# Reordering the tensor engine's step list (latent, key and merge transposes), moving the PE's constants wait, and deferring the last tile's branch C query norm on the vector engine

A Trainium2 kernel in raw Bass, reviewed for correctness before it was run.

## The reference

~~~python
import jax, jax.numpy as jnp
from jax import lax
import numpy as np
D_MODEL = 1024
BATCH = 1
SEQ = 128
DEPTH = 2
DEC_BATCH = 1
DEC_SEQ = 512
PAST_LEN = 256
GRID_W = 64
EPS = 1e-6
ROPE_THETA = 10000.0
BLOCK = 128
N_BRANCH = 3
A_HEADS = 8
A_NOPE = 64
A_ROPE = 32
A_QK = A_NOPE + A_ROPE
A_V = 64
Q_LORA = 384
KV_LORA = 256
B_GROUPS = 8
B_WIDTH = 512
B_CHUNK = 128
C_HEADS = 8
C_KV_HEADS = 2
C_GROUP = C_HEADS // C_KV_HEADS
C_HEAD_DIM = 64
WINDOW = 128
P_HEADS = 8
N_KEYS = 128
N_EXPERTS = N_KEYS * N_KEYS
P_QDIM = 256
P_TOPK = 16
TOKEN_BLOCK = 128
IN_SIZES = (Q_LORA, KV_LORA, A_ROPE, 2 * B_WIDTH, C_HEADS * C_HEAD_DIM,
            C_KV_HEADS * C_HEAD_DIM, C_KV_HEADS * C_HEAD_DIM, N_BRANCH * D_MODEL)
IN_DIM = sum(IN_SIZES)
IN_OFFSETS = tuple(sum(IN_SIZES[:i + 1]) for i in range(len(IN_SIZES) - 1))
kernel_name = 'hybrid_diffusion_prefix_trunk_step'
def rmsnorm(x, g):
    xf = x.astype(jnp.float32)
    y = xf * lax.rsqrt(jnp.mean(xf * xf, axis=-1, keepdims=True) + EPS)
    return (y * g.astype(jnp.float32)).astype(x.dtype)
def axial_rope(n_tokens, dim):
    rows = n_tokens // GRID_W
    row = jnp.repeat(jnp.arange(rows, dtype=jnp.float32), GRID_W)
    col = jnp.tile(jnp.arange(GRID_W, dtype=jnp.float32), rows)
    quarter = dim // 4
    inv_freq = ROPE_THETA ** (-jnp.arange(quarter, dtype=jnp.float32) / quarter)
    ang = jnp.concatenate([row[:, None] * inv_freq, col[:, None] * inv_freq], axis=-1)
    return jnp.cos(ang), jnp.sin(ang)
def apply_rope(x, cos, sin):
    half = x.shape[-1] // 2
    shape = (x.shape[1],) + (1,) * (x.ndim - 3) + (half,)
    c, s = cos.reshape(shape), sin.reshape(shape)
    x1, x2 = x[..., :half], x[..., half:]
    return jnp.concatenate([x1 * c - x2 * s, x2 * c + x1 * s], axis=-1).astype(x.dtype)
def softmax_with_sink(s, sink):
    m = jnp.maximum(jnp.max(s, axis=-1, keepdims=True), sink)
    e = jnp.exp(s - m)
    return e / (jnp.sum(e, axis=-1, keepdims=True) + jnp.exp(sink - m))
def dense_attention(q, k, v, sink=None):
    b, sq, hk, g, d = q.shape
    scale = d ** -0.5
    qb = jnp.moveaxis(q.reshape(b, sq // BLOCK, BLOCK, hk, g, d), 1, 0)
    def attend(q_blk):
        s = jnp.einsum('bqhgd,bkhd->bhgqk', q_blk, k).astype(jnp.float32) * scale
        if sink is None:
            p = jax.nn.softmax(s, axis=-1)
        else:
            p = softmax_with_sink(s, sink.astype(jnp.float32)[None, :, :, None, None])
        return jnp.einsum('bhgqk,bkhd->bqhgd', p.astype(v.dtype), v)
    o = lax.map(attend, qb)
    return jnp.moveaxis(o, 0, 1).reshape(b, sq, hk, g, v.shape[-1])
def windowed_attention(q, k, v, k_ctx, v_ctx, sink):
    b, s, hk, g, d = q.shape
    nb = s // BLOCK
    scale = d ** -0.5
    qb = q.reshape(b, nb, BLOCK, hk, g, d)
    def bands(t):
        tp = jnp.pad(t, ((0, 0), (BLOCK, BLOCK), (0, 0), (0, 0)))
        blk = tp.reshape(b, nb + 2, BLOCK, hk, t.shape[-1])
        return jnp.concatenate([blk[:, :-2], blk[:, 1:-1], blk[:, 2:]], axis=2)
    kb, vb = bands(k), bands(v)
    s_loc = jnp.einsum('bnqhgd,bnkhd->bnhgqk', qb, kb).astype(jnp.float32) * scale
    qpos = jnp.arange(nb)[:, None] * BLOCK + jnp.arange(BLOCK)[None, :]
    kpos = jnp.arange(nb)[:, None] * BLOCK - BLOCK + jnp.arange(3 * BLOCK)[None, :]
    valid = ((jnp.abs(qpos[:, :, None] - kpos[:, None, :]) <= WINDOW)
             & (kpos >= 0)[:, None, :] & (kpos < s)[:, None, :])
    s_loc = jnp.where(valid[None, :, None, None], s_loc, jnp.finfo(jnp.float32).min)
    s_ctx = jnp.einsum('bnqhgd,blhd->bnhgql', qb, k_ctx).astype(jnp.float32) * scale
    p = softmax_with_sink(jnp.concatenate([s_loc, s_ctx], axis=-1),
                          sink.astype(jnp.float32)[None, None, :, :, None, None])
    p = p.astype(v.dtype)
    o = (jnp.einsum('bnhgqk,bnkhd->bnqhgd', p[..., :3 * BLOCK], vb)
         + jnp.einsum('bnhgql,blhd->bnqhgd', p[..., 3 * BLOCK:], v_ctx))
    return o.reshape(b, s, hk, g, d)
def mla_keys_values(ckv_n, krope, w_ukv, g_k):
    b, s, _ = ckv_n.shape
    kv = (ckv_n @ w_ukv).reshape(b, s, A_HEADS, A_NOPE + A_V)
    k_nope, v = kv[..., :A_NOPE], kv[..., A_NOPE:]
    k_rope = jnp.broadcast_to(krope[:, :, None, :], (b, s, A_HEADS, A_ROPE))
    return rmsnorm(jnp.concatenate([k_nope, k_rope], axis=-1), g_k), v
def rope_tail(x, cos, sin):
    return jnp.concatenate([x[..., :A_NOPE], apply_rope(x[..., A_NOPE:], cos, sin)], axis=-1)
def chunk_mlp(z, g_v, w_s, b_s):
    z = jax.nn.gelu(z)
    u, v = z[..., :B_WIDTH], z[..., B_WIDTH:]
    v = rmsnorm(v, g_v)
    b, s, _ = v.shape
    vc = v.reshape(b, s // B_CHUNK, B_CHUNK, B_GROUPS, B_WIDTH // B_GROUPS)
    vm = jnp.einsum('gpq,bnqgc->bnpgc', w_s, vc) + b_s.T[None, None, :, :, None]
    return u * vm.reshape(b, s, B_WIDTH)
def peer(h, w_pq, keys, u_tab, v_tab):
    b, s, d = h.shape
    hb_all = h.reshape(-1, TOKEN_BLOCK, d)
    def one(hb):
        t = hb.shape[0]
        q = (hb @ w_pq).reshape(t, P_HEADS, 2, P_QDIM // 2)
        sc = jnp.einsum('thpd,hpkd->thpk', q, keys).astype(jnp.float32)
        sv, si = lax.top_k(sc, P_TOPK)
        cand = (sv[:, :, 0, :, None] + sv[:, :, 1, None, :]).reshape(t, P_HEADS, P_TOPK * P_TOPK)
        cidx = (si[:, :, 0, :, None] * N_KEYS + si[:, :, 1, None, :]).reshape(t, P_HEADS, P_TOPK * P_TOPK)
        cv, ci = lax.top_k(cand, P_TOPK)
        eidx = jnp.take_along_axis(cidx, ci, axis=-1)
        gate = jax.nn.softmax(cv, axis=-1)
        act = jax.nn.gelu(jnp.einsum('thkd,td->thk', u_tab[eidx], hb).astype(jnp.float32))
        return jnp.einsum('thk,thkd->td', (gate * act).astype(hb.dtype), v_tab[eidx])
    return lax.map(one, hb_all).reshape(b, s, d)
def branches(h, lw, rope, ctx_cache):
    b, s, _ = h.shape
    cq, ckv, krope, zb, qc, kc, vc, gate_logits = jnp.split(h @ lw['w_in'], IN_OFFSETS, axis=-1)
    ckv = rmsnorm(ckv, lw['g_kv_lora'])
    qa = rmsnorm((rmsnorm(cq, lw['g_q_lora']) @ lw['w_uq']).reshape(b, s, A_HEADS, A_QK), lw['g_qk_a_q'])
    ka, va = mla_keys_values(ckv, krope, lw['w_ukv'], lw['g_qk_a_k'])
    qc = rmsnorm(qc.reshape(b, s, C_KV_HEADS, C_GROUP, C_HEAD_DIM), lw['g_qk_c_q'])
    kc = rmsnorm(kc.reshape(b, s, C_KV_HEADS, C_HEAD_DIM), lw['g_qk_c_k'])
    vc = vc.reshape(b, s, C_KV_HEADS, C_HEAD_DIM)
    sink = lw['sink_c'].reshape(C_KV_HEADS, C_GROUP)
    if ctx_cache is None:
        oa = dense_attention(qa[:, :, :, None], ka, va)
        oc = dense_attention(qc, kc, vc, sink)
        new_ctx = (ckv, krope, kc, vc)
    else:
        cos_a, sin_a, cos_c, sin_c = rope
        ctx_ckv, ctx_krope, ctx_k, ctx_v = ctx_cache
        ka_ctx, va_ctx = mla_keys_values(ctx_ckv, ctx_krope, lw['w_ukv'], lw['g_qk_a_k'])
        qa = rope_tail(qa, cos_a, sin_a)
        ka = rope_tail(ka, cos_a, sin_a)
        oa = dense_attention(qa[:, :, :, None], jnp.concatenate([ka, ka_ctx], axis=1),
                             jnp.concatenate([va, va_ctx], axis=1))
        oc = windowed_attention(apply_rope(qc, cos_c, sin_c), apply_rope(kc, cos_c, sin_c), vc,
                                ctx_k, ctx_v, sink)
        new_ctx = None
    ob = chunk_mlp(zb, lw['g_v_b'], lw['w_s_b'], lw['b_s_b'])
    gates = jax.nn.sigmoid(gate_logits.reshape(b, s, N_BRANCH, D_MODEL))
    merged = (gates[:, :, 0] * (oa.reshape(b, s, A_HEADS * A_V) @ lw['w_o_a'])
              + gates[:, :, 1] * (ob @ lw['w_o_b'])
              + gates[:, :, 2] * (oc.reshape(b, s, C_HEADS * C_HEAD_DIM) @ lw['w_o_c']))
    return merged @ lw['w_out'], new_ctx
def layer(x, cond, lw, rope, ctx_cache):
    sh1, sc1, g1, sh2, sc2, g2 = jnp.split(jax.nn.silu(cond) @ lw['w_mod'] + lw['b_mod'], 6, axis=-1)
    h = rmsnorm(x, lw['g_attn_norm']) * (1 + sc1) + sh1
    mix, new_ctx = branches(h, lw, rope, ctx_cache)
    x = x + g1 * mix
    h = rmsnorm(x, lw['g_ffn_norm']) * (1 + sc2) + sh2
    x = x + g2 * peer(h, lw['w_pq'], lw['peer_keys'], lw['peer_u'], lw['peer_v'])
    return x, new_ctx
def setup_inputs(seed: int = 0) -> dict:
    key = jax.random.key(seed)
    keys = jax.random.split(key, 40)
    counter = iter(range(40))
    f32 = jnp.float32
    L, D = DEPTH, D_MODEL
    def nrm(shape, scale=1.0):
        return jax.random.normal(keys[next(counter)], shape, f32) * scale
    def gain(shape):
        return 1.0 + 0.02 * jax.random.normal(keys[next(counter)], shape, f32)
    return {
        'x_prompt': nrm((BATCH, SEQ, D)),
        'x_sample': nrm((DEC_BATCH, DEC_SEQ, D)),
        'c': nrm((DEC_BATCH, D)),
        'cache_mla_ckv': nrm((DEC_BATCH, L, PAST_LEN, KV_LORA)),
        'cache_mla_krope': nrm((DEC_BATCH, L, PAST_LEN, A_ROPE)),
        'cache_swa_k': nrm((DEC_BATCH, L, PAST_LEN, C_KV_HEADS, C_HEAD_DIM)),
        'cache_swa_v': nrm((DEC_BATCH, L, PAST_LEN, C_KV_HEADS, C_HEAD_DIM)),
        'c_ctx': nrm((D,)),
        'w_mod': nrm((L, D, 6 * D), D ** -0.5),
        'b_mod': nrm((L, 6 * D), 0.02),
        'g_attn_norm': gain((L, D)),
        'w_in': nrm((L, D, IN_DIM), D ** -0.5),
        'g_q_lora': gain((L, Q_LORA)),
        'w_uq': nrm((L, Q_LORA, A_HEADS * A_QK), Q_LORA ** -0.5),
        'g_kv_lora': gain((L, KV_LORA)),
        'w_ukv': nrm((L, KV_LORA, A_HEADS * (A_NOPE + A_V)), KV_LORA ** -0.5),
        'g_qk_a_q': gain((L, A_QK)),
        'g_qk_a_k': gain((L, A_QK)),
        'w_o_a': nrm((L, A_HEADS * A_V, D), (A_HEADS * A_V) ** -0.5),
        'g_v_b': gain((L, B_WIDTH)),
        'w_s_b': nrm((L, B_GROUPS, B_CHUNK, B_CHUNK), B_CHUNK ** -0.5),
        'b_s_b': gain((L, B_GROUPS, B_CHUNK)),
        'w_o_b': nrm((L, B_WIDTH, D), B_WIDTH ** -0.5),
        'g_qk_c_q': gain((L, C_HEAD_DIM)),
        'g_qk_c_k': gain((L, C_HEAD_DIM)),
        'sink_c': nrm((L, C_HEADS), 0.5),
        'w_o_c': nrm((L, C_HEADS * C_HEAD_DIM, D), (C_HEADS * C_HEAD_DIM) ** -0.5),
        'w_out': nrm((L, D, D), D ** -0.5),
        'g_ffn_norm': gain((L, D)),
        'w_pq': nrm((L, D, P_HEADS * P_QDIM), D ** -0.5),
        'peer_keys': nrm((L, P_HEADS, 2, N_KEYS, P_QDIM // 2), (P_QDIM // 2) ** -0.5),
        'peer_u': nrm((L, N_EXPERTS, D), D ** -0.5),
        'peer_v': nrm((L, N_EXPERTS, D), P_HEADS ** -0.5),
    }
def reference(x_prompt, x_sample, c, cache_mla_ckv, cache_mla_krope, cache_swa_k, cache_swa_v, c_ctx,
              w_mod, b_mod, g_attn_norm, w_in, g_q_lora, w_uq, g_kv_lora, w_ukv, g_qk_a_q, g_qk_a_k,
              w_o_a, g_v_b, w_s_b, b_s_b, w_o_b, g_qk_c_q, g_qk_c_k, sink_c, w_o_c, w_out, g_ffn_norm,
              w_pq, peer_keys, peer_u, peer_v):
    n_lat = x_sample.shape[1]
    rope = axial_rope(n_lat, A_ROPE) + axial_rope(n_lat, C_HEAD_DIM)
    ctx_cond = c_ctx[None, None, :]
    lat_cond = c[:, None, :]
    y_prompt, y_sample = x_prompt, x_sample
    ckv_list, krope_list, k_list, v_list = [], [], [], []
    for l in range(DEPTH):
        lw = {
            'w_mod': w_mod[l], 'b_mod': b_mod[l], 'g_attn_norm': g_attn_norm[l], 'w_in': w_in[l],
            'g_q_lora': g_q_lora[l], 'w_uq': w_uq[l], 'g_kv_lora': g_kv_lora[l], 'w_ukv': w_ukv[l],
            'g_qk_a_q': g_qk_a_q[l], 'g_qk_a_k': g_qk_a_k[l], 'w_o_a': w_o_a[l], 'g_v_b': g_v_b[l],
            'w_s_b': w_s_b[l], 'b_s_b': b_s_b[l], 'w_o_b': w_o_b[l], 'g_qk_c_q': g_qk_c_q[l],
            'g_qk_c_k': g_qk_c_k[l], 'sink_c': sink_c[l], 'w_o_c': w_o_c[l], 'w_out': w_out[l],
            'g_ffn_norm': g_ffn_norm[l], 'w_pq': w_pq[l], 'peer_keys': peer_keys[l],
            'peer_u': peer_u[l], 'peer_v': peer_v[l],
        }
        y_prompt, (ckv_l, krope_l, k_l, v_l) = layer(y_prompt, ctx_cond, lw, None, None)
        ckv_list.append(ckv_l)
        krope_list.append(krope_l)
        k_list.append(k_l)
        v_list.append(v_l)
        ctx_cache = (cache_mla_ckv[:, l], cache_mla_krope[:, l], cache_swa_k[:, l], cache_swa_v[:, l])
        y_sample, _ = layer(y_sample, lat_cond, lw, rope, ctx_cache)
    new_mla_ckv = jnp.stack(ckv_list, axis=1)
    new_mla_krope = jnp.stack(krope_list, axis=1)
    new_swa_k = jnp.stack(k_list, axis=1)
    new_swa_v = jnp.stack(v_list, axis=1)
    return (y_prompt, y_sample, new_mla_ckv, new_mla_krope, new_swa_k, new_swa_v)
_drawn_inputs = setup_inputs
def setup_inputs(seed=0):
    import zlib
    import numpy as np
    out = dict(_drawn_inputs(seed))
    spreads = {}
    factors = {'cache_mla_krope': 3.046,
     'g_q_lora': 8.0,
     'g_kv_lora': 2.932,
     'g_qk_a_q': 8.0,
     'g_qk_a_k': 8.0,
     'g_v_b': 3.384,
     'b_s_b': 3.232,
     'g_qk_c_q': 8.0,
     'g_qk_c_k': 2.955,
     'sink_c': 55.168,
     'cache_swa_k': 3.11,
     'cache_swa_v': 3.986}
    for name, (base, spread) in spreads.items():
        noise = np.random.default_rng([zlib.crc32(name.encode()), seed]).standard_normal(out[name].shape)
        drawn = base * np.exp(spread * noise) if base else spread * noise
        out[name] = __import__('jax').numpy.asarray(drawn.astype(out[name].dtype))
    for name, factor in factors.items():
        out[name] = (out[name] * factor).astype(out[name].dtype)
    return out
~~~

## The kernel before

This version passed the check below.

Parts that the change does not touch are left out, as marked.

~~~python
from contextlib import ExitStack
import concourse.bass as bass
from concourse import mybir
ALU = mybir.AluOpType
ACT = mybir.ActivationFunctionType
AX = mybir.AxisListType
F32 = mybir.dt.float32
U32 = mybir.dt.uint32
P = 128
D = 1024
L = 2
NT = 5
NKT = NT + 2
DK = D // P
EPS = 1e-6
H = 8
NOPE, ROPE, AQK = 64, 32, 96
QL, KVL = 384, 256
CD, CKV = 64, 2
TOPK = 16
NEXP = 128 * 128
SLOTS = H * TOPK
NEG = -1e30
LOW = -3.0e38
GAINS = {}
_at = 0
for _n, _s in (("kv", KVL), ("q", QL), ("qa", AQK), ("ka", AQK), ("v", 512), ("qc", CD), ("kc", CD), ("sink", H)):
    GAINS[_n] = (_at, _s)
    _at += _s
NG = _at
UNIT = 2048
NU = 5
UNITS = ([(("mod", b, k), 2048) for b in range(12) for k in range(2)]
         + [(("kv", 0, k), 4 * 288) for k in range(2)]
         + [(("cq", 0, k), 4 * 384) for k in range(2)]
         + [(("ukv", 0, 0), 2048)]
         + [(("u", 0, k), 2048) for k in range(2)]
         + [(("uq", 0, k), 3 * 384) for k in range(2)]
         + [(("v", 0, k), 2048) for k in range(2)]
         + [(("kc", 0, k), 1024) for k in range(2)]
         + [(("ws", 0, 0), 1024)]
         + [(("qc", 0, k), 2048) for k in range(2)]
         + [((n, 2 * b + c, k), 2048) for b in range(3) for c in range(2) for n, k in (("gate", 0), ("gate", 1), ("proj", 0))]
         + [(("out", c, k), 2048) for c in range(2) for k in range(2)]
         + [(("pq", q, 0), 2048) for q in range(8)])
UNO = {}
_at = 0
for _i, (_n, _s) in enumerate(UNITS):
    UNO[_n] = (_i, _at, _s)
    _at += P * _s
WTOTAL = _at
HEAD = 12 - NT
def tensor_steps():
    s = []
    for b in range(12):
        s += [("mod", b)]
        s += [("hT", 0, b - HEAD)] if b >= HEAD else []
    s += [("kv", i) for i in range(NT)] + [("cq", i) for i in range(NT)]
    for i in range(NKT):
        s += [("ckvT", i)] if i < NT else []
        s += [("ukv", i, 0), ("ukv", i, 1)]
        s += [("kaT", i - 1)] if i else []
        s += [("u", i)] if i < NT else [("cqT", i - NT), ("uq", i - NT, 0), ("uq", i - NT, 1)]
    s += [("kaT", NKT - 1)]
    for i in range(NKT - NT, NT):
        s += [("cqT", i), ("uq", i, 0), ("uq", i, 1)]
    s += [("v", i) for i in range(NT)] + [("kc", i) for i in range(NT)]
    s += [("vm", i) for i in range(NT)]
    s += [("qc", i) for i in range(NT)] + [("kcT", i) for i in range(NT)]
    n = 2 * H * NT
    s += [("qT", 0)]
    for u in range(n + 2):
        if u < n:
            s += [("s", u)]
        if 1 <= u <= n:
            s += [("PT", u - 1)]
        if u % H == 5 and u + 3 < n:
            s += [("qT", u // H + 1)]
        if u >= 2:
            s += [("O", u - 2)]
            if u - 2 > 2 * H and (u - 2) % (2 * H) == 1:
                s += [("oT", (u - 2) // (2 * H) - 1, j) for j in range(2)]
    s += [("oT", NT - 1, j) for j in range(2)]
    for bc in range(6):
        for i in range(NT):
            s += [("g", bc, i), ("p", bc, i)]
    for i in range(NT):
        s += [("mT", i), ("o", i, 0), ("o", i, 1)]
        s += [("hT", 1, i - 1)] if i else []
    s += [("hT", 1, NT - 1)]
    for q in range(16):
        s += [("pq", q)]
        s += [("sc", q - 1)] if q else []
    s += [("sc", 15)]
    return s
STEPS = tensor_steps()
ONE = ("mod", "kv", "cq", "ukv", "u", "uq", "v", "vm", "qc", "kc", "g", "p", "o")
TWO = ("hT", "ckvT", "kaT", "cqT", "kcT", "qT", "s", "PT", "oT", "mT", "pq", "sc")
ONES = [s for s in STEPS if s[0] in ONE]
PAIRS = [s for s in STEPS if s[0] in TWO]
ONE_NO = {s: j for j, s in enumerate(ONES)}
PAIR_NO = {s: j for j, s in enumerate(PAIRS)}
NB1, NB2 = 2, 3
LAST_USE = {}
for _n in UNO:
    LAST_USE[_n] = {"mod": lambda b: ("mod", b), "kv": lambda b: ("kv", 4), "cq": lambda b: ("cq", 4),
                    "ukv": lambda b: ("ukv", NKT - 1, 1), "u": lambda b: ("u", 4), "uq": lambda b: ("uq", 4, 1),
                    "v": lambda b: ("v", 4), "ws": lambda b: ("vm", 4), "qc": lambda b: ("qc", 4),
                    "kc": lambda b: ("kc", 4), "gate": lambda b: ("p", b, 4), "proj": lambda b: ("p", b, 4),
                    "out": lambda b: ("o", 4, 1), "pq": lambda b: ("pq", 2 * b + 1)}[_n[0]](_n[1])
NORMS = ([(("n", 0), NT, D)] + [(("ckv", i), 1, KVL) for i in range(NT)] + [(("cq", i), 1, QL) for i in range(NT)]
         + [(("ka", i), H, AQK) for i in range(NKT)] + [(("qa", i), H, AQK) for i in range(NT)]
         + [(("v", i), 1, 512) for i in range(NT)]
         + [(("kc", i), CKV, CD) for i in range(NT)] + [(("qc", i), H, CD) for i in range(NT)]
         + [(("n", 1, i), 1, D) for i in range(NT)])
NORM_AT = {}
_at = 0
for _i, (_k, _c, _w) in enumerate(NORMS):
    NORM_AT[_k] = (_i, _at, _c, _w)
    _at += _c
NSTAT = _at
def a_keys(i):
    return [0] if i == 0 else list(range(1, NKT))
def c_keys(i):
    return [0] if i == 0 else [NT, NT + 1] + [t for t in (i - 1, i, i + 1) if 1 <= t < NT]
def unit_keys(u):
    i, r = divmod(u, 2 * H)
    return a_keys(i) if r < H else c_keys(i)
RING = 8
GRP = 2
BODY = 32
TURNS = SLOTS // BODY
NGRP = BODY // GRP
HALF = BODY // 2
REFILL = NGRP // 2 + 1
# ... lines 136 to 140 left out
def build(nc, ins, outs):
    with ExitStack() as ctx:
        sb = lambda n, s, d=F32: ctx.enter_context(nc.sbuf_tensor(n, s, d))
        def signal(name, layer):
            return Signal(ctx.enter_context(nc.semaphore(name)), layer)
# ... lines 146 to 182 left out
        sg = [scr(512 * r, 512) for r in range(2)]
        mT = [scr(1024 + D * r, D) for r in range(2)]
        kaT = big[0:AQK, 0:7168].rearrange("p (h t) -> p h t", h=H)
        va = big[:, 7168:].rearrange("p (t n) -> p t n", t=NKT)
# ... lines 187 to 193 left out
        pqT = big[:, 0:16 * NT * P].rearrange("p (t q n) -> p t q n", t=NT, q=16)
        kcT = kcv[0:CD, 0:1792].rearrange("p (g t) -> p g t", g=CKV)
        vc = kcv[:, 1792:2688].rearrange("p (t n) -> p t n", t=NKT)
        g2 = kcv[:, 0:2048].rearrange("p (s n) -> p s n", s=2)
# ... lines 198 to 226 left out
        ps = ctx.enter_context(nc.psum_tensor("ps", [P, 8, 512], F32))
# ... lines 228 to 230 left out
        modd = nc.dram_tensor("mod_rows", [2, 6144], F32, kind="Internal").ap()
        def uses(n, total, b):
            return (total - b + n - 1) // n
        x_in = signal("x_in", 0)
        const_in = signal("const_in", 0)
        cond_in = signal("cond_in", 0)
        cond_ready = signal("cond_ready", 0)
# ... lines 238 to 269 left out
        ob_ready = signal("ob_ready", NT)
        qc_in = signal("qc_in", NT)
        qc_ready = signal("qc_ready", NT)
        kc_in = signal("kc_in", NT)
        kc_ready = signal("kc_ready", NT)
# ... lines 275 to 317 left out
        def _(sp):
            with sp.Fori(0, L) as l:
                for n, (name, size) in enumerate(UNITS):
                    if n >= NU:
                        last = LAST_USE[UNITS[n - NU][0]]
                        if last in ONE_NO:
                            sp.wait_ge(one_full.sem, one_full.at(l, ONE_NO[last] + 1))
                            alone(sp)
                        else:
                            sp.wait_ge(pair_full.sem, pair_full.at(l, PAIR_NO[last] + 1))
                            alone(sp)
# ... lines 329 to 332 left out
            for i in range(NT):
                dst = outs["y_prompt"][0] if i == 0 else outs["y_sample"][0, (i - 1) * P:i * P, :]
                sp.dma_start(dst, x[:, i, :]).then_inc(y_stored.sem, 16)
            sp.wait_ge(y_stored.sem, 16 * NT)
        @block.gpsimd
        def _(pool):
            for i in range(NT):
                src = ins["x_prompt"][0] if i == 0 else ins["x_sample"][0, (i - 1) * P:i * P, :]
                pool.dma_start(x[:, i, :], src).then_inc(x_in.sem, 16)
            nc.gpsimd.memset(zeros[:], 0.0)
            nc.gpsimd.memset(mhalf[:], -0.5)
            nc.gpsimd.memset(ones[:], 1.0)
            nc.gpsimd.memset(base[:], 0.0).then_inc(const_ready.sem, 1)
            pool.wait_ge(const_ready.sem, 1)
            alone(pool)
            with pool.Fori(0, L) as l:
                for e, (key, cols, width) in enumerate(NORMS):
                    _, at, _, _ = NORM_AT[key]
                    pool.wait_ge(ss_ready.sem, ss_ready.at(l, e + 1))
                    alone(pool)
                    nc.gpsimd.tensor_scalar(ss[:, at:at + cols], ss[:, at:at + cols], 1.0 / width, EPS,
                                            ALU.mult, ALU.add).then_inc(mid_ready.sem, 1)
                    pool.wait_ge(mid_ready.sem, mid_ready.at(l, e + 1))
                    alone(pool)
                    nc.gpsimd.tensor_tensor(rstd[:, at:at + cols], ss[:, at:at + cols],
                                            mhalf[:].to_broadcast([P, cols]), ALU.pow).then_inc(rstd_ready.sem, 1)
                for i in range(NT):
                    with pool.Fori(0, TURNS) as t:
                        for s in range(BODY):
                            if s % HALF == 0:
                                pool.wait_ge(half_ready.sem, l * half_ready.layer + t * 2 + (2 * i * TURNS + s // HALF + 1))
                            pool.wait_ge(slot_used.sem, l * slot_used.layer + t * BODY + (i * SLOTS + s + 1))
                            alone(pool)
                            pool.indirect_dma_start(
                                out=ring[s % RING], out_offset=None, in_=ins["experts"],
                                in_offset=bass.IndirectOffsetOnAxis(ap=ihead[:, s:s + 1], axis=0)
                            ).then_inc(g_land[s % RING].sem, 16)
                pool.drain().then_inc(layer_end.sem, 1)
                pool.wait_ge(layer_end.sem, layer_end.at(l, 5))
                alone(pool)
        @block.tensor
        def _(pe):
            MM = nc.tensor.matmul
            TR = nc.tensor.transpose
            pe.wait_ge(cond_ready.sem, 2)
            pe.wait_ge(const_in.sem, 16 * 3)
            pe.wait_ge(const_ready.sem, 1)
            with pe.Fori(0, L) as l:
                landed = set()
                def unit(name, k):
                    n = UNO[name][0]
                    if name not in landed:
                        landed.add(name)
                        pe.wait_ge(w_land[n % NU].sem, w_land[n % NU].at(l, 16 * (n // NU + 1)))
                    return unit_in(name, 0, k)
                def project(dst, i, name, cols):
                    for k in range(DK):
                        w = unit((name[0], name[1], k // 4), 4)
                        last = MM(dst[:, 0:cols], hT[:, k, i * P:(i + 1) * P], w[:, k % 4, :], start=k == 0, stop=k == DK - 1)
                    return last
                for step in STEPS:
                    kind, i = step[0], step[1]
                    if step in ONE_NO:
                        j = ONE_NO[step]
                        if j >= NB1:
                            pe.wait_ge(one_free[j % NB1].sem, one_free[j % NB1].at(l, j // NB1))
                        dst = one_of(step)
                    elif step in PAIR_NO:
                        j = PAIR_NO[step]
                        if j >= NB2:
                            pe.wait_ge(pair_free[j % NB2].sem, pair_free[j % NB2].at(l, j // NB2))
                        dst = pair_of(step)
                    if kind == "mod":
                        for k in range(DK):
                            w = unit(("mod", i, k // 4), 4)
                            last = MM(dst[0:2, :], cond[:, k, :], w[:, k % 4, :], start=k == 0, stop=k == DK - 1)
                        last.then_inc(one_full.sem, 1)
                    elif kind == "hT":
                        phase, i = step[1:]
                        if (phase, i) == (1, NT - 1):
                            j = PAIR_NO[("pq", 0)]
                            pe.wait_ge(pair_free[j % NB2].sem, pair_free[j % NB2].at(l, j // NB2))
                            pe.wait_ge(hT_ready.sem, hT_ready.at(l, 2 * NT - 1))
                            w = unit(("pq", 0, 0), 16)
                            for k in range(DK):
                                MM(pair_of(("pq", 0))[:, 0:512], w[:, k, :], hT[:, k, 0:512], start=k == 0, stop=k == DK - 1)
                        pe.wait_ge(h_ready.sem, h_ready.at(l, phase * NT + i + 1))
                        src = h2[:, i, :] if phase else hbuf[i % 2]
                        for k in range(DK):
                            last = TR(dst[:, k * P:(k + 1) * P], src[:, k * P:(k + 1) * P], ident[:])
                        last.then_inc(pair_full.sem, 1)
                    elif kind in ("kv", "cq", "u", "v", "qc", "kc"):
                        if kind == "kv":
                            pe.wait_ge(hT_ready.sem, hT_ready.at(l, i + 1))
                        cols = {"kv": 288, "cq": QL, "kc": 256}.get(kind, 512)
                        project(dst, i, (kind, 0), cols).then_inc(one_full.sem, 1)
                    elif kind == "ckvT":
                        pe.wait_ge(ckv_ready.sem, ckv_ready.at(l, i + 1))
                        for k in range(2):
                            last = TR(dst[:, k * P:(k + 1) * P], z0[i][:, k * P:(k + 1) * P], ident[:])
                        last.then_inc(pair_full.sem, 1)
                    elif kind == "ukv":
                        half = step[2]
                        if i < NT:
                            pe.wait_ge(ckvT_ready.sem, ckvT_ready.at(l, i + 1))
                            src = latT[i % 2].rearrange("p (k t) -> p k t", k=3)
                        else:
                            pe.wait_ge(layer_in.sem, layer_in.at(l, layer_in.layer))
                            src = ckvT_ctx[:, :, (i - NT) * P:(i - NT + 1) * P]
                        w = unit(("ukv", 0, 0), 2)
                        for k in range(2):
                            last = MM(dst, src[:, k, :], w[:, k, half * 512:(half + 1) * 512], start=k == 0, stop=k == 1)
                        last.then_inc(one_full.sem, 1)
                    elif kind == "kaT":
# ... lines 447 to 449 left out
                        last.then_inc(pair_full.sem, 1)
                    elif kind == "cqT":
                        pe.wait_ge(cq_ready.sem, cq_ready.at(l, i + 1))
                        for k in range(3):
                            last = TR(dst[:, k * P:(k + 1) * P], zq[i][:, k * P:(k + 1) * P], ident[:])
                        last.then_inc(pair_full.sem, 1)
                    elif kind == "uq":
                        pe.wait_ge(cqT_ready.sem, cqT_ready.at(l, i + 1))
                        w = unit(("uq", 0, step[2]), 3)
                        for k in range(3):
                            last = MM(dst[:, 0:384], latT[i % 2][:, k * P:(k + 1) * P], w[:, k, :], start=k == 0, stop=k == 2)
                        last.then_inc(one_full.sem, 1)
                    elif kind == "vm":
# ... lines 463 to 466 left out
                        last.then_inc(one_full.sem, 1)
                    elif kind == "kcT":
                        pe.wait_ge(kc_ready.sem, kc_ready.at(l, i + 1))
                        alone(pe)
                        for g in range(CKV):
                            last = TR(dst[0:CD, g * P:(g + 1) * P], kcb[i][:, g * CD:(g + 1) * CD], ident[:])
                        last.then_inc(pair_full.sem, 1)
                    elif kind == "qT":
                        t, m = divmod(i, 2)
                        if m == 0:
                            pe.wait_ge(qa_ready.sem, qa_ready.at(l, t + 1))
                            src, w = z[:, t, 1024:1792], AQK
                        else:
                            pe.wait_ge(qc_ready.sem, qc_ready.at(l, t + 1))
                            alone(pe)
                            src, w = z[:, t, 512:1024], CD
                        for h in range(H):
                            last = TR(dst[0:w, h * P:(h + 1) * P], src[:, h * w:(h + 1) * w], ident[:])
                        last.then_inc(pair_full.sem, 1)
                    elif kind == "s":
                        t, r = divmod(i, 2 * H)
                        m, h = divmod(r, H)
                        ks = unit_keys(i)
                        w, kT, g = (AQK, kaT, h) if m == 0 else (CD, kcT, h // (H // CKV))
                        if h == 0:
                            pe.wait_ge(qT_ready.sem, qT_ready.at(l, 2 * t + m + 1))
# ... lines 493 to 517 left out
                    elif kind == "O":
# ... lines 519 to 528 left out
                        for k, kt in enumerate(ks):
                            v = va[:, kt, h * 64:(h + 1) * 64] if m == 0 else vc[:, kt, h // (H // CKV) * CD:(h // (H // CKV) + 1) * CD]
                            last = MM(one[m][:, h * 64:(h + 1) * 64], ptb[i % 2][:, k * P:(k + 1) * P], v, start=k == 0, stop=k == len(ks) - 1)
                        last.then_inc(o_done.sem, 1)
                    elif kind == "oT":
                        pe.wait_ge(o_moved.sem, o_moved.at(l, 2 * i + 2))
                        if step[2] == 0:
                            pe.wait_ge(ob_ready.sem, ob_ready.at(l, i + 1))
                            blocks = [otok[:, k * P:(k + 1) * P] for k in range(4)] + [z[:, i, k * P:(k + 1) * P] for k in range(4)]
                        else:
                            blocks = [otok[:, 512 + k * P:512 + (k + 1) * P] for k in range(4)]
                        for k, src in enumerate(blocks):
# ... lines 541 to 547 left out
                    elif kind == "p":
# ... lines 549 to 554 left out
                        last.then_inc(one_full.sem, 1)
                    elif kind == "mT":
                        pe.wait_ge(merge_done.sem, merge_done.at(l, 5 * NT + i + 1))
                        for k in range(DK):
                            last = TR(dst[:, k * P:(k + 1) * P], merged[:, i, k * P:(k + 1) * P], ident[:])
                        last.then_inc(pair_full.sem, 1)
                    elif kind == "o":
                        pe.wait_ge(mT_ready.sem, mT_ready.at(l, i + 1))
                        for k in range(DK):
                            w = unit(("out", step[2], k // 4), 4)
                            last = MM(dst, mT[i % 2][:, k * P:(k + 1) * P], w[:, k % 4, :], start=k == 0, stop=k == DK - 1)
                        last.then_inc(one_full.sem, 1)
                    elif kind == "pq":
# ... lines 568 to 574 left out
                        if i % 2 and i // 2 >= 8 - NU:
                            r = i // 2 - (8 - NU)
                            pe.drain().then_inc(slot_used.sem, 1 if r < NU - 1 else RING - (NU - 1))
                    elif kind == "sc":
                        if i == 0:
# ... lines 580 to 608 left out
        def _(act):
            A = nc.scalar.activation
            act.dma_start(cond[:], ins["cond"]).then_inc(cond_in.sem, 16)
            act.dma_start(ident[:], ins["ident"]).then_inc(const_in.sem, 16)
            act.dma_start(mask[:], ins["mask"]).then_inc(const_in.sem, 16)
            act.dma_start(rope[:], ins["rope"]).then_inc(const_in.sem, 16)
            act.wait_ge(cond_in.sem, 16)
            A(sq[:, 0:2 * DK], cond[:].rearrange("p k s -> p (k s)"), ACT.Sigmoid).then_inc(cond_ready.sem, 1)
            with act.Fori(0, L) as l:
# ... lines 618 to 620 left out
                act.dma_start(bs[:], row("b_s").rearrange("a p n -> (a p) n")).then_inc(layer_in.sem, 16)
                act.dma_start(kcT[:, :, NT * P:], row("ctx_kT").rearrange("a p g t -> (a p) g t")).then_inc(layer_in.sem, 16)
                act.dma_start(vc[:, NT:, :], row("ctx_v").rearrange("a p t n -> (a p) t n")).then_inc(layer_in.sem, 16)
                act.dma_start(grow, row("g_norm")[:, 0:D].partition_broadcast(P).rearrange("p a n -> p (a n)")).then_inc(rows_in.sem, 16)
# ... lines 625 to 630 left out
                for step in STEPS:
# ... lines 632 to 638 left out
                    if kind == "hT":
                        phase, i = step[1:]
                        act.wait_ge(full.sem, full.at(l, j + 1))
                        A(hT[:, :, i * P:(i + 1) * P], src.rearrange("p (k t) -> p k t", k=DK), ACT.Copy).then_inc(freed.sem, 1)
                        act.drain().then_inc(hT_ready.sem, 1)
                        if step == ("hT", 0, NT - 1):
                            act.dma_start(ckvT_ctx, row("ctx_ckvT").rearrange("a p k t -> (a p) k t")).then_inc(layer_in.sem, 16)
                            act.dma_start(kr_ctx, row("ctx_kr").rearrange("a p n -> (a p) n")).then_inc(layer_in.sem, 16)
                    elif kind in ("kv", "cq", "qc"):
                        if step == ("kv", 0):
                            act.wait_ge(mod_ready.sem, mod_ready.at(l, 2))
                            act.dma_start(modd[:, 2 * D:], modrow[:, 2 * D:]).then_inc(mod_stored.sem, 16)
                        dst, ready = {"kv": (z0[i], z0_ready), "cq": (zq[i], zq_ready), "qc": (z[:, i, 512:1024], qc_in)}[kind]
                        act.wait_ge(full.sem, full.at(l, j + 1))
                        A(dst, src[:, 0:dst.shape[1]], ACT.Copy).then_inc(freed.sem, 1)
# ... lines 654 to 700 left out
                    elif kind == "kcT":
                        act.wait_ge(full.sem, full.at(l, j + 1))
                        A(kcT[:, :, i * P:(i + 1) * P], src[0:CD, 0:256].rearrange("p (g t) -> p g t", g=CKV), ACT.Copy).then_inc(freed.sem, 1)
                        act.drain().then_inc(kcT_ready.sem, 1)
                        if i == 0:
                            act.dma_start(outs["new_swa_k"][0, bass.ds(l, 1)].rearrange("a p g n -> (a p) (g n)"), kcb[0]).then_inc(kv_stored.sem, 16)
                            act.dma_start(outs["new_swa_v"][0, bass.ds(l, 1)].rearrange("a p g n -> (a p) (g n)"), vc[:, 0, :]).then_inc(kv_stored.sem, 16)
                    elif kind == "qT":
                        w = AQK if i % 2 == 0 else CD
                        act.wait_ge(full.sem, full.at(l, j + 1))
                        A(qTb[i % 2][0:w, :], src[0:w, :], ACT.Copy).then_inc(freed.sem, 1)
# ... lines 712 to 721 left out
                    elif kind == "oT":
                        n = 8 if step[2] == 0 else 4
                        act.wait_ge(full.sem, full.at(l, j + 1))
                        A(oT[i][:, 8 * step[2]:8 * step[2] + n, :], src[:, 0:n * P].rearrange("p (k t) -> p k t", k=n), ACT.Copy).then_inc(freed.sem, 1)
# ... lines 726 to 734 left out
                    elif kind == "g":
# ... lines 736 to 740 left out
                        act.drain().then_inc(sg_ready.sem, 1)
                    elif kind == "mT":
                        act.wait_ge(full.sem, full.at(l, j + 1))
                        if i >= 2:
                            act.wait_ge(one_full.sem, one_full.at(l, ONE_NO[("o", i - 2, 1)] + 1))
                        A(mT[i % 2], src, ACT.Copy).then_inc(freed.sem, 1)
                        act.drain().then_inc(mT_ready.sem, 1)
                        if i == 0:
# ... lines 749 to 778 left out
        def _(dve):
            V = nc.vector
            TT, TS, STT = V.tensor_tensor, V.tensor_scalar, V.scalar_tensor_tensor
            dve.wait_ge(cond_ready.sem, 1)
            cflat = cond[:].rearrange("p k s -> p (k s)")
            TT(cflat, cflat, sq[:, 0:2 * DK], ALU.mult).then_inc(cond_ready.sem, 1)
            dve.wait_ge(const_in.sem, 16 * 3)
            dve.wait_ge(const_ready.sem, 1)
            with dve.Fori(0, L) as l:
# ... lines 788 to 793 left out
                def squares(key, src, width):
                    e, s, _ = stat(key)
                    V.tensor_tensor_reduce(out=sq[:, 0:width], in0=src, in1=src, scale=1.0, scalar=0.0,
                                           op0=ALU.mult, op1=ALU.add, accum_out=s).then_inc(ss_ready.sem, 1)
                def head_squares(key, src3, heads, n):
                    e, s, _ = stat(key)
                    t = sq[:, 0:heads * n].rearrange("p (h n) -> p h n", h=heads)
# ... lines 801 to 803 left out
                def wait_rstd(key):
                    e, _, r = stat(key)
                    dve.wait_ge(rstd_ready.sem, rstd_ready.at(l, e + 1))
                    return r
                def head_norm(key, src3, heads, n, gname):
                    r = wait_rstd(key)
                    TT(src3, src3, r.unsqueeze(2).to_broadcast([P, heads, n]), ALU.mult)
                    dve.drain()
                    TT(src3, src3, gain(gname, heads), ALU.mult)
                    dve.drain()
                def rotate(src3, heads, half, tile, at):
                    c = rope[:, tile - 1, at:at + half].unsqueeze(1).to_broadcast([P, heads, half])
                    s = rope[:, tile - 1, at + half:at + 2 * half].unsqueeze(1).to_broadcast([P, heads, half])
# ... lines 817 to 835 left out
                dve.wait_ge(layer_in.sem, layer_in.at(l, 80))
                for name, d in (("qa", AQK), ("qc", CD)):
                    a, n = GAINS[name]
                    TS(gains[:, a:a + n], gains[:, a:a + n], float(d) ** -0.5, None, ALU.mult)
# ... lines 840 to 884 left out
                for i in range(NKT):
                    k3 = kbuf[i % 2].rearrange("p (h n) -> p h n", h=H)
                    if i < NT:
                        kr = z0[i][:, KVL:288]
                    else:
                        if i == NT:
                            dve.wait_ge(layer_in.sem, layer_in.at(l, layer_in.layer))
# ... lines 892 to 894 left out
                    dve.drain()
                    head_squares(("ka", i), k3, H, AQK)
                    head_norm(("ka", i), k3, H, AQK, "ka")
                    if 1 <= i < NT:
                        rotate(k3[:, :, NOPE:], H, ROPE // 2, i, 0)
                    dve.drain().then_inc(ka_ready.sem, 1)
                for i in range(NT + 1):
                    if i < NT:
                        dve.wait_ge(qa_in.sem, qa_in.at(l, 2 * i + 2))
                        head_squares(("qa", i), z[:, i, 1024:1792].rearrange("p (h n) -> p h n", h=H), H, AQK)
                        dve.drain()
                    if i:
                        q3 = z[:, i - 1, 1024:1792].rearrange("p (h n) -> p h n", h=H)
                        head_norm(("qa", i - 1), q3, H, AQK, "qa")
                        if i > 1:
                            rotate(q3[:, :, NOPE:], H, ROPE // 2, i - 1, 0)
                        dve.drain().then_inc(qa_ready.sem, 1)
                a, n = GAINS["v"]
                for i in range(NT + 1):
                    if i < NT:
                        dve.wait_ge(v_in.sem, v_in.at(l, i + 1))
                        squares(("v", i), vb[i], 512)
                        dve.drain()
                    if i:
                        r = wait_rstd(("v", i - 1))
                        STT(vb[i - 1], vb[i - 1], r, gains[:, a:a + n], ALU.mult, ALU.mult).then_inc(v_ready.sem, 1)
                for i in range(NT):
                    k3 = kcb[i].rearrange("p (h n) -> p h n", h=CKV)
                    dve.wait_ge(kc_in.sem, kc_in.at(l, i + 1))
                    head_squares(("kc", i), k3, CKV, CD)
                    dve.drain()
                for i in range(NT):
                    j = ONE_NO[("vm", i)]
                    dve.wait_ge(u_in.sem, u_in.at(l, i + 1))
                    dve.wait_ge(one_full.sem, one_full.at(l, j + 1))
                    t = sq[:, 0:512].rearrange("p (g n) -> p g n", g=H)
                    TT(t, one_of(("vm", i)).rearrange("p (g n) -> p g n", g=H), bs[:].unsqueeze(2).to_broadcast([P, H, 64]), ALU.add).then_inc(one_free[j % NB1].sem, 1)
                    dve.drain()
                    TT(z[:, i, 0:512], z[:, i, 0:512], sq[:, 0:512], ALU.mult).then_inc(ob_ready.sem, 1)
                    dve.drain()
                for i in range(NT):
                    k3 = kcb[i].rearrange("p (h n) -> p h n", h=CKV)
                    head_norm(("kc", i), k3, CKV, CD, "kc")
                    if i:
                        rotate(k3, CKV, CD // 2, i, 32)
                    dve.drain().then_inc(kc_ready.sem, 1)
                for i in range(NT + 1):
                    if i < NT:
                        dve.wait_ge(qc_in.sem, qc_in.at(l, i + 1))
                        head_squares(("qc", i), z[:, i, 512:1024].rearrange("p (h n) -> p h n", h=H), H, CD)
                        dve.drain()
                    if i:
                        q3 = z[:, i - 1, 512:1024].rearrange("p (h n) -> p h n", h=H)
                        head_norm(("qc", i - 1), q3, H, CD, "qc")
                        if i > 1:
                            rotate(q3, H, CD // 2, i - 1, 32)
                        dve.drain().then_inc(qc_ready.sem, 1)
                for step in STEPS:
                    kind, i = step[0], step[1]
                    if kind == "s":
                        n = len(unit_keys(i)) * P + i % (2 * H) // H
                        dve.wait_ge(pair_full.sem, pair_full.at(l, PAIR_NO[step] + 1))
                        V.tensor_reduce(negm[:, i:i + 1], pair_of(step)[:, 0:n], AX.X, ALU.max, negate=True).then_inc(max_ready.sem, 1)
                    elif kind == "PT":
                        n = len(unit_keys(i)) * P
                        j = PAIR_NO[step]
                        dve.wait_ge(pair_full.sem, pair_full.at(l, j + 1))
                        if i >= 2:
                            dve.wait_ge(o_done.sem, o_done.at(l, i - 1))
                        V.tensor_copy(ptb[i % 2][:, 0:n], pair_of(step)[:, 0:n]).then_inc(pair_free[j % NB2].sem, 1)
                        dve.drain().then_inc(pt_ready.sem, 1)
                    elif kind == "O" and i % H == H - 1:
                        t, m = divmod(i // H, 2)
                        r = rsum[:, i - H + 1:i + 1]
                        dve.wait_ge(o_done.sem, o_done.at(l, i + 1))
                        V.reciprocal(r, r)
                        dve.drain()
                        if m == 0 and t:
                            dve.wait_ge(pair_full.sem, pair_full.at(l, PAIR_NO[("oT", t - 1, 1)] + 1))
                        TT(otok[:, 512 * m:512 * (m + 1)].rearrange("p (h n) -> p h n", h=H),
                           one[m].rearrange("p (h n) -> p h n", h=H), r.unsqueeze(2).to_broadcast([P, H, 64]), ALU.mult).then_inc(o_moved.sem, 1)
                    elif kind == "p":
                        bc, t = step[1:]
                        b, c = divmod(bc, 2)
                        n = bc * NT + t
                        j = ONE_NO[step]
                        dve.wait_ge(sg_ready.sem, sg_ready.at(l, n + 1))
                        dve.wait_ge(one_full.sem, one_full.at(l, j + 1))
                        m = merged[:, t, c * 512:(c + 1) * 512]
                        if b == 0:
                            TT(m, one_of(step), sg[n % 2], ALU.mult).then_inc(one_free[j % NB1].sem, 1)
                            dve.drain().then_inc(merge_done.sem, 1)
                        else:
                            TT(sq[:, 0:512], one_of(step), sg[n % 2], ALU.mult).then_inc(one_free[j % NB1].sem, 1)
                            dve.drain()
                            TT(m, m, sq[:, 0:512], ALU.add).then_inc(merge_done.sem, 1)
                            dve.drain()
# ... lines 992 to 1131 left out
def lay_out(inputs):
    import numpy as np
    a = {k: np.ascontiguousarray(v) for k, v in inputs.items()}
    def unit(l, name):
        kind, b, k = name
        blocks = lambda w: w.reshape(-1, P, w.shape[1]).transpose(1, 0, 2)
        w_in = a["w_in"][l]
        first = {"cq": (0, 384), "kv": (384, 672), "u": (672, 1184), "v": (1184, 1696), "qc": (1696, 2208), "kc": (2208, 2464)}
        if kind in first:
            lo, hi = first[kind]
# ... lines 1142 to 1151 left out
        if kind == "ukv":
            w = a["w_ukv"][l].reshape(KVL, H, 2, 64).transpose(0, 2, 1, 3).reshape(KVL, D)
            return blocks(w)
        if kind == "uq":
            return blocks(a["w_uq"][l][:, 384 * k:384 * (k + 1)])
        if kind == "ws":
# ... lines 1158 to 1172 left out
    r["ctx_kT"] = np.ascontiguousarray(a["cache_swa_k"][0].transpose(0, 3, 2, 1))
    r["ctx_v"] = np.ascontiguousarray(a["cache_swa_v"][0].reshape(L, 2, P, CKV * CD).transpose(0, 2, 1, 3))
    r["ctx_ckvT"] = np.ascontiguousarray(a["cache_mla_ckv"][0].reshape(L, 2 * P, 2, P).transpose(0, 3, 2, 1))
    r["ctx_kr"] = np.ascontiguousarray(a["cache_mla_krope"][0].reshape(L, 2, P, ROPE).transpose(0, 2, 1, 3).reshape(L, P, 2 * ROPE))
# ... lines 1177 to 1181 left out
def shape_constants():
# ... lines 1183 to 1187 left out
    parts = []
    for dim in (ROPE, CD):
        quarter = dim // 4
        inv = (np.float32(10000.0) ** (-np.arange(quarter, dtype=np.float32) / np.float32(quarter))).astype(np.float32)
# ... lines 1192 to 1195 left out
_OUTS = {
# ... lines 1197 to 1199 left out
def kernel(**inputs):
# ... lines 1201 to 1204 left out
    ins = {n: nc.dram_tensor(f"in_{n}", v.shape, mybir.dt.from_np(v.dtype), kind="ExternalInput").ap() for n, v in arrays.items()}
    outs = {n: nc.dram_tensor(f"out_{n}", s, F32, kind="ExternalOutput").ap() for n, s in _OUTS.items()}
# ... lines 1207 to 1210 left out
~~~

## The change

The change keeps the tensor engine from stalling on a PSUM-to-SBUF copy it has only just requested. Apart from `ckvT(0)` and `mT(0)`, each `ckvT`, `cqT` and `mT` transpose is issued one step ahead of the projection that needs it, and the `kcT` transposes are placed among the `qc` projections. The PE waits for the identity, mask and rope loads only at its first transpose, so the modulation matmuls can start earlier. On the vector engine the query norm of the last tile moves into the attention loop, well before its transpose, so the first scores are reduced sooner.

~~~diff
--- before.py
+++ after.py
@@ -55,19 +55,22 @@
     for b in range(12):
         s += [("mod", b)]
         s += [("hT", 0, b - HEAD)] if b >= HEAD else []
     s += [("kv", i) for i in range(NT)] + [("cq", i) for i in range(NT)]
+    s += [("ckvT", 0)]
     for i in range(NKT):
-        s += [("ckvT", i)] if i < NT else []
         s += [("ukv", i, 0), ("ukv", i, 1)]
+        s += [("ckvT", i + 1)] if i + 1 < NT else [("cqT", i + 1 - NT)]
         s += [("kaT", i - 1)] if i else []
-        s += [("u", i)] if i < NT else [("cqT", i - NT), ("uq", i - NT, 0), ("uq", i - NT, 1)]
+        s += [("u", i)] if i < NT else [("uq", i - NT, 0), ("uq", i - NT, 1)]
     s += [("kaT", NKT - 1)]
     for i in range(NKT - NT, NT):
-        s += [("cqT", i), ("uq", i, 0), ("uq", i, 1)]
+        s += [("cqT", i + 1)] if i + 1 < NT else []
+        s += [("uq", i, 0), ("uq", i, 1)]
     s += [("v", i) for i in range(NT)] + [("kc", i) for i in range(NT)]
     s += [("vm", i) for i in range(NT)]
-    s += [("qc", i) for i in range(NT)] + [("kcT", i) for i in range(NT)]
+    for i in range(NT):
+        s += [("qc", i)] + {2: [("kcT", 0), ("kcT", 1)], 3: [("kcT", 2), ("kcT", 3), ("kcT", 4)]}.get(i, [])
     n = 2 * H * NT
     s += [("qT", 0)]
     for u in range(n + 2):
         if u < n:
@@ -83,10 +86,11 @@
     s += [("oT", NT - 1, j) for j in range(2)]
     for bc in range(6):
         for i in range(NT):
             s += [("g", bc, i), ("p", bc, i)]
+    s += [("mT", 0)]
     for i in range(NT):
-        s += [("mT", i), ("o", i, 0), ("o", i, 1)]
+        s += [("o", i, 0)] + ([("mT", i + 1)] if i + 1 < NT else []) + [("o", i, 1)]
         s += [("hT", 1, i - 1)] if i else []
     s += [("hT", 1, NT - 1)]
     for q in range(16):
         s += [("pq", q)]
@@ -374,9 +378,8 @@
         def _(pe):
             MM = nc.tensor.matmul
             TR = nc.tensor.transpose
             pe.wait_ge(cond_ready.sem, 2)
-            pe.wait_ge(const_in.sem, 16 * 3)
             pe.wait_ge(const_ready.sem, 1)
             with pe.Fori(0, L) as l:
                 landed = set()
                 def unit(name, k):
@@ -408,8 +411,10 @@
                             last = MM(dst[0:2, :], cond[:, k, :], w[:, k % 4, :], start=k == 0, stop=k == DK - 1)
                         last.then_inc(one_full.sem, 1)
                     elif kind == "hT":
                         phase, i = step[1:]
+                        if (phase, i) == (0, 0):
+                            pe.wait_ge(const_in.sem, 16 * 3)
                         if (phase, i) == (1, NT - 1):
                             j = PAIR_NO[("pq", 0)]
                             pe.wait_ge(pair_free[j % NB2].sem, pair_free[j % NB2].at(l, j // NB2))
                             pe.wait_ge(hT_ready.sem, hT_ready.at(l, 2 * NT - 1))
@@ -937,25 +942,33 @@
                     head_norm(("kc", i), k3, CKV, CD, "kc")
                     if i:
                         rotate(k3, CKV, CD // 2, i, 32)
                     dve.drain().then_inc(kc_ready.sem, 1)
-                for i in range(NT + 1):
-                    if i < NT:
-                        dve.wait_ge(qc_in.sem, qc_in.at(l, i + 1))
-                        head_squares(("qc", i), z[:, i, 512:1024].rearrange("p (h n) -> p h n", h=H), H, CD)
-                        dve.drain()
+                def query_squares(i):
+                    dve.wait_ge(qc_in.sem, qc_in.at(l, i + 1))
+                    head_squares(("qc", i), z[:, i, 512:1024].rearrange("p (h n) -> p h n", h=H), H, CD)
+                    dve.drain()
+                def query_norm(i):
+                    q3 = z[:, i, 512:1024].rearrange("p (h n) -> p h n", h=H)
+                    head_norm(("qc", i), q3, H, CD, "qc")
                     if i:
-                        q3 = z[:, i - 1, 512:1024].rearrange("p (h n) -> p h n", h=H)
-                        head_norm(("qc", i - 1), q3, H, CD, "qc")
-                        if i > 1:
-                            rotate(q3, H, CD // 2, i - 1, 32)
-                        dve.drain().then_inc(qc_ready.sem, 1)
+                        rotate(q3, H, CD // 2, i, 32)
+                    dve.drain().then_inc(qc_ready.sem, 1)
+                for i in range(NT - 1):
+                    query_squares(i)
+                    if i:
+                        query_norm(i - 1)
+                query_norm(NT - 2)
                 for step in STEPS:
                     kind, i = step[0], step[1]
                     if kind == "s":
                         n = len(unit_keys(i)) * P + i % (2 * H) // H
                         dve.wait_ge(pair_full.sem, pair_full.at(l, PAIR_NO[step] + 1))
                         V.tensor_reduce(negm[:, i:i + 1], pair_of(step)[:, 0:n], AX.X, ALU.max, negate=True).then_inc(max_ready.sem, 1)
+                        if i == 2 * H + 2:
+                            query_squares(NT - 1)
+                        elif i == 2 * H + 3:
+                            query_norm(NT - 1)
                     elif kind == "PT":
                         n = len(unit_keys(i)) * P
                         j = PAIR_NO[step]
                         dve.wait_ge(pair_full.sem, pair_full.at(l, j + 1))
~~~

## The check

The check is the build for the chip, then a run in the instruction-level simulator with its race detector on. The run must end, and the outputs must be finite and agree with the reference within bounds. The ways it can end:

A. it passes
B. a data race: two accesses to the same memory (SBUF, PSUM or DRAM) that nothing orders, a PSUM bank conflict among them
C. a semaphore race: a wait that different increments can meet, or an increment or clear that is not ordered with a wait and can change what the wait sees
D. deadlock or hang: instructions wait on each other for ever, whether the build finds the cycle, the simulator stops, or the run times out
E. NaN or inf turns up in an output or on the way
F. wrong values: finite, but they differ from the reference by more than the check allows
G. a read of memory that was never written or still holds another tile's data, or an access out of bounds
H. the build refuses the kernel: no space, an operand or instruction that the hardware rules do not allow, or a check of the builder such as low-precision accumulation
I. the chip stops the program with an error

## The review, before the run

**Ring numbering.** The order of `ONES` is unchanged, because only kinds in `TWO` move. The SP's `LAST_USE` waits on `one_full` and the `one_free` counts therefore keep their meaning. The number of pairs is also unchanged. Pairs 0–4 are `hT`, 5–21 are the reordered `ckvT`/`kaT`/`cqT`, 22–26 are `kcT`, and `qT 0` is still 27. PE and ACT both walk `STEPS`, so `pair_full` and `pair_free[j % 3]` stay in step.

**`latT[i % 2]`.**
- `ckvT(i)` still follows `ukv(i-1,1)`, so the previous reader of its slot, `ukv(i-2,*)`, is earlier.
- `cqT(0)` reuses slot 0 after `ckvT(4)`. It is now issued right after `ukv(4,1)`, the last reader; `ukv(5)` and `ukv(6)` read `ckvT_ctx`.
- `cqT(1)` follows `ukv(3)`, `cqT(2)` follows `uq(0,1)`, `cqT(3)` follows `uq(1,1)` and `cqT(4)` follows `uq(2,1)`.
- ACT's copy needs `pair_full` of the transpose. The Trainium skill's "TensorE: Matmul & The Clock Gate" says matmuls complete in program order, so those reads are finished. ACT's own guard is not shown. For `cqT(0)`, one naming `ukv(5,1)` or a later `ukv` step would now hang.

**Readiness for early transposes.** `cqT(0)` needs `cq_ready`. The pool engine serves `NORMS` with `cq` before `ka`, and the shown `ka` and `qa` loops contain no `cq` work. `cq_ready` therefore does not depend on later PE steps.

**`kbuf`.** `kaT(i-2)` is still issued before `ukv(i,0)`.

**`kcT` among `qc`.** `kcT(0)` needs `kc_ready` 1. DVE raises it after the `vm` loop and before any `qc_in` wait. DVE then waits for `qc_in` only up to 4. ACT reaches `qc(3)` after `kcT(1)`, which needs `kc_ready` 2, already raised. There is no cycle. `qc(4)` and all `kcT` copies precede ACT's `qT(0)` copy, so `qT_ready` still covers them before `s(0)`. The stores of `kcb[0]` follow `kc_ready`, then PE, then `pair_full`.

**`mT`.** ACT guards with `one_full.at(l, ONE_NO[("o", i - 2, 1)] + 1)`. For `mT(i+1)` that is `o(i-1,1)`, issued before `o(i,0)`. The pairs run mT0, mT1, mT2, hT10, mT3, hT11, mT4, hT12, hT13, hT14, pq0. The early `pq 0` matmul needs `hT12` freed, and its `hT_ready` wait for 2·NT−1 already implies that.

**Constants.** Steps `mod` 0–7 read only `cond` and weights. The first use of `ident` is `hT(0,0)`, directly after the moved wait. DVE keeps its own `const_in` wait. The wait for 48 repeats in trip two, where it is already satisfied.

**Deferred query norm.** Tile 4's squares run at score unit 18 and its norm at unit 19. The reader, `qT(9)`, is issued at u = 69 and waits for `qc_ready` 5. There are still five `qc_ready` increments and, for the `qc` norms, five `ss_ready` increments per layer. `qc 4` still precedes `("n", 1, 0)`, so the pool's in-order loop agrees. `query_squares(NT - 1)` waits for `qc_in` 5, raised before `qT(0)`; the norm waits only on the pool. Both end in `dve.drain()`. `rotate` gets the same tile index as before, and arithmetic is unchanged.

**Least trust.** `query_squares`/`query_norm` now use `sq` and whatever scratch `rotate` takes while attention is live. If either overlapped `ptb`, `qTb`, `otok` or the exponent buffer, this would be a race. The visible code uses `sq` as a DVE temporary, and ACT touches it only in the preamble. The later `p` steps use `sq` beside `sg`. Nothing visible puts it in an attention buffer. `z[:, 4, 512:1024]` has no other visible reader or writer until `qT(9)`.

No new operand shapes or tensors appear, and no read moves ahead of its write.

Chances: A 75%, B 10%, C 3%, D 6%, E 1%, F 3%, G 1%, H 1%, I 0%.

Forecast: A

## The result

The version passed the check.

## Which parts matter

Each of these was run through the same check:

- the change without its part at lines 378 to 378 (from `pe.wait_ge(const_in.sem, 16 * 3)`) of the kernel before: passed the check
- the change without its part at lines 412 to 412 (from `if (phase, i) == (1, NT - 1):`) of the kernel before: passed the check

## Why

The run passed, so what follows explains why each moved piece stays ordered. The runs with a part left out bear only on the `const_in` wait. The rest comes from reading the code and from the one passing run.

**The constants wait.** With the early `pe.wait_ge(const_in.sem, 16 * 3)` kept, the check passes. With the new wait at `hT(0,0)` left out, so that the PE has no `const_in` wait, it passes too.

So, as far as the check sees, the identity is ordered before the first transpose by another path. The likely one is `pe.wait_ge(h_ready.sem, ...)`, which stands before the `TR`. The vector engine runs `dve.wait_ge(const_in.sem, 16 * 3)` before its layer loop, and only then can it help make `hbuf`. That the vector engine raises `h_ready` is an inference. On that reading the moved wait is a second cover for `ident`. `mod` 0–7, which precede `hT(0,0)`, read only `cond` and weights.

**`latT[i % 2]`.** `ckvT(i + 1)` follows `ukv(i, 1)`, so the last reader of its slot, `ukv(i - 1, *)`, is already issued. `cqT(0)` follows `ukv(4, 1)`, `cqT(1)` follows `ukv(3, 1)`, and `cqT(2)`, `cqT(3)` and `cqT(4)` follow `uq(0, 1)`, `uq(1, 1)` and `uq(2, 1)`. ACT's `ckvT` and `cqT` copies are not printed; if they wait for the transpose's full count, as its printed copies out of PSUM do, those reads are finished, because matmuls complete in issue order.

Issuing `cqT` two steps ahead would put `cqT(2)` before `uq(0, *)`. The order of issue would then no longer protect slot 0, and something else, such as an explicit wait in ACT, would have to (not run).

**`mT[i % 2]`.** ACT waits on `ONE_NO[("o", i - 2, 1)]`, a step name and not a position, so the guard follows the move. For `mT(i + 1)` it names `o(i - 1, 1)`, issued before `o(i, 0)`.

**Ring counts.** `PAIR_NO` and `ONE_NO` are computed from `STEPS`, which both the PE and ACT walk. Only `TWO` kinds moved, so `ONES` is unchanged; no pair is added or dropped before `pq`, so every `LAST_USE` number is unchanged too. The pair count before attention is still 27, so `qT 0` keeps its place.

**`kcT` among `qc`.** In PE order `kcT(0)` now precedes `qc(3)`. It waits for `kc_ready`, which the vector engine raises in the `kc` norm loop. That loop stands before `for i in range(NT - 1): query_squares(i)`, so it needs no `qc` step.

Had the `kc` norms stood after that loop, the PE would wait at `kcT(0)` ahead of `qc(3)`. The vector engine would wait in `query_squares(3)` for `qc_in` 4, which needs `qc(3)`. That is a deadlock (not run).

**The deferred norm.** The squares run after score unit 18 and the norm after unit 19. The reader `qT(9)` is issued at u = 69, since 69 % 8 = 5 and 69 // 8 + 1 = 9, and it waits for `qc_ready` 5. Each layer still raises `qc_ready` five times, and `ss_ready` is raised in the order of `NORMS`.

Placed after the vector engine's `s` 70, the norm would deadlock: the PE waits at `qT(9)`, before `s` 70, while the vector engine waits for `s` 70's `pair_full` (not run).

The old `i - 1` with `if i > 1` and the new `i` with `if i` select the same tiles and the same rope rows, so the values do not change.

**Not settled.** No run isolates the reordered transposes, the `kcT` placement or the deferred norm. The gain in time was not measured either.

## On a chip

The pass covers ordering and values in the simulator, not the stalls the change is meant to remove; no timing is shown. The Trainium skill's "PSUM — Partial Sum Buffer" says a bank collision on the chip is neither arbitrated nor stalled and ends with status 1004, so the new interleaving on the chip still rests on the same semaphores, and nothing shown ran it there.

## The review in hindsight

The forecast was right. The steps that decided it were the slot-by-slot count for `latT[i % 2]`, the check that `kc_ready` is raised "after the `vm` loop and before any `qc_in` wait", and placing `qT(9)` at u = 69, far behind units 18 and 19.

There is one omission, not an error. On the constants the review wrote: "The first use of `ident` is `hT(0,0)`, directly after the moved wait." It treated that wait as the cover and noted the vector engine's own `const_in` wait only in passing. The run without the moved wait passed. Following `h_ready` from the PE's transpose back towards `dve.wait_ge(const_in.sem, 16 * 3)` could have suggested that the wait is redundant, although the place where `h_ready` is raised is not printed.

Its stated least trust, `sq` and the scratch of `rotate` during attention, was a fair doubt; the passing run with the race detector found no race there.

## What to carry to other kernels

When steps in one engine's order are moved, list for each transpose or copy the last reader of the slot it refills, and check that a wait before the refill still covers this reader's completion, by naming it or through a later step that is known to complete after it. For work deferred on another engine, find where the consumer waits and confirm that the producer reaches its increment without needing any step behind that wait. When a wait is moved, ask also whether another semaphore chain already carries the same order: here the check passed even with the moved wait left out, which hints at such a chain but does not by itself show it.
